# A change to a kernel

A Trainium2 kernel in raw Bass. Each change is traced through the code before it is run; then its result is given, and at the end why.

## The inputs

From the reference program:

~~~python
D_MODEL = 1024
BATCH = 1
SEQ = 512
DEPTH = 1
FOX_HEADS = 8
FOX_HEAD_DIM = 64
FOX_WIDTH = FOX_HEADS * FOX_HEAD_DIM
DIFF_HEADS = 4
DIFF_QK_DIM = 64
DIFF_V_DIM = 2 * DIFF_QK_DIM
DIFF_WIDTH = DIFF_HEADS * DIFF_V_DIM
BRANCH_WIDTH = 512
N_BRANCHES = 2
BLOCK_Q = 128
ROPE_THETA = 10000.0
NORM_EPS = 1e-6
SUBLN_EPS = 1e-5
SPLIT_SIZES = [
    FOX_WIDTH,
    FOX_WIDTH,
    FOX_WIDTH,
    FOX_HEADS,
    FOX_WIDTH,
    DIFF_HEADS * 2 * DIFF_QK_DIM,
    DIFF_HEADS * 2 * DIFF_QK_DIM,
    DIFF_WIDTH,
    DIFF_WIDTH,
    N_BRANCHES * D_MODEL,
]
N_IN = sum(SPLIT_SIZES)
SPLIT_POINTS = [int(v) for v in np.cumsum(SPLIT_SIZES)[:-1]]
MEM_LEN = 256
A_HEADS = 8
A_HEAD_DIM = 64
A_WIDTH = A_HEADS * A_HEAD_DIM
MOBA_BLOCK = 256
MOBA_TOPK = 3
Q_BLOCK = 128
G_HEADS = 4
G_WIDTH = D_MODEL - A_WIDTH
G_HEAD_V = G_WIDTH // G_HEADS
G_KEY_WIDTH = G_WIDTH // 2
G_HEAD_K = G_KEY_WIDTH // G_HEADS
G_GATE_RANK = 16
G_GATE_NORM = 16.0
G_CHUNK = 64
X_HEADS = 4
def setup_inputs(seed=0):
    out = dict(first_inputs(seed))
    for name, value in second_inputs(seed + 1).items():
        if name != "x":
            out[name + "_2"] = value
    return out
def setup_inputs(seed=0):
    import zlib
    import numpy as np
    out = dict(_drawn_inputs(seed))
    spreads = {}
    factors = {'b_gate_2': 3.925,
     'g_norm_2': 4.151,
     'norm_xattn_2': 8.0,
     'norm_mem_2': 8.0,
     'norm_mlp_2': 6.568}
    for name, (base, spread) in spreads.items():
        noise = np.random.default_rng([zlib.crc32(name.encode()), seed]).standard_normal(out[name].shape)
        drawn = base * np.exp(spread * noise) if base else spread * noise
        out[name] = __import__('jax').numpy.asarray(drawn.astype(out[name].dtype))
    for name, factor in factors.items():
        out[name] = (out[name] * factor).astype(out[name].dtype)
    return out
~~~

## The kernel

This version passes the check below. Parts that the changes do not touch are left out, as marked.

~~~python
from contextlib import ExitStack
import math
import numpy as np
import concourse.bass as bass
from concourse import mybir
F32 = mybir.dt.float32
F32R = mybir.dt.float32r
BF16 = mybir.dt.bfloat16
I32 = mybir.dt.int32
ALU = mybir.AluOpType
ACT = mybir.ActivationFunctionType
AX = mybir.AxisListType.X
P = 128
T = 512
NT = T // P
D = 1024
KT = D // P
MEM = 256
HD = 64
FF_CHUNKS = 4
# ... lines 21 to 28 left out
BIAS_COLS = 384
LEVELS = [64, 32, 16, 8, 4, 2, 1]
HALF = 1024
SLOTS = 4
# ... lines 33 to 35 left out
class Plan:
    def __init__(self):
        self.halves, self.groups = {}, {}
        self.half_name, self.half_last_step = [], []
        self.group_step, self.kind, self.act_n, self.dve_n = [], [], [], []
        self.steps = 0
    def half(self, name, n=1):
# ... lines 43 to 55 left out
    def t_halves(self, name, kind, n=1):
        for _ in range(n):
            self.group(name, kind)
            self.half(name)
    def m_quarters(self, name, kind, pairs=1, tiles=NT):
        for _ in range(pairs):
            for _ in range(3):
                self.steps += 1
                self.half(name)
            self.group(name, kind, tiles)
            self.half(name)
# ... lines 67 to 70 left out
    def attention(self, name, kind, tiles, per_head, filling):
        for m in range(tiles + 5):
            if fill_ends(filling, m) is not None:
                at = filling_at(filling, m)
                phase, groups = FILLING[filling][at.unit][0], FILLING[filling][at.unit][4]
# ... lines 76 to 82 left out
FILLING = {"fox": [("qa", 2, 0, 4, 2), ("ka", 2, 8, 4, 2), ("za", 0, 16, 5, 4)],
# ... lines 84 to 90 left out
        self.unit, self.group, self.part, self.place = unit, group, part, place
def filling_at(attention, m):
    place = 0
    for u, (_, _, first, span, groups) in enumerate(FILLING[attention]):
        if first <= m < first + groups * span:
            group, part = divmod(m - first, span)
# ... lines 97 to 111 left out
def make_plan():
# ... lines 113 to 123 left out
    for _ in range(4):
        p.t_halves("gates", "A", 4)
        for _ in range(2):
            p.group("gates", "D", 2)
            p.half("gates")
    p.m_quarters("out1", "AD", 2)
# ... lines 130 to 137 stand in the diff
        p.group("levels", "D", 4)
        if lev % 2 == 1:
            p.t_halves("rg", "A")
    p.group("gla_pv", "A", 4)
    p.group("gnorm", "A", 4)
# ... lines 143 to 156 left out
PLAN = make_plan()
S0 = {"fox": 0, "diff": 32, "moba": 64, "x": 96}
R0 = {"norm1": 0, "fox": 8, "diff": 40, "mix": 56, "moba": 64, "mem": 96, "nx": 100, "x": 108, "nmlp": 124}
# ... lines 160 to 162 left out
N0 = {"norm1": 0, "mix": 4, "mem": 8, "nx": 10, "nmlp": 14, "final": 18, "post": 22}
def shape_constants():
    half = HD // 2
# ... lines 166 to 173 left out
    one_hot = (np.arange(32)[:, None] == bucket[None, :]).astype(np.float32)
# ... lines 175 to 179 left out
    def __init__(self, half=0, step=0, act=0, dve=0):
        self.half, self.step, self.act, self.dve = half, step, act, dve
HERE = Offsets()
def gate_offsets(i):
    return Offsets(half=i * 12, step=i * 16, act=i * 8, dve=i * 8)
def mlp_offsets(i):
    return Offsets(half=i * 16, step=i * 22, act=i * 8, dve=i * 16)
def two_blocks_kernel(nc, a, out):
# ... lines 188 to 199 left out
    G, K_, ST, AN, DN = PLAN.groups, PLAN.kind, PLAN.group_step, PLAN.act_n, PLAN.dve_n
    U, LAST = PLAN.halves, PLAN.half_last_step
    with ExitStack() as ctx:
        def region(*sets):
# ... lines 204 to 211 left out
            ctx.enter_context(nc.sbuf_tensor(f"region_of_{sets[0][0][0]}", [P, (size + 31) // 32 * 8], F32))
            return made
        def sb(name, shape, dt):
            return ctx.enter_context(nc.sbuf_tensor(name, shape, dt))
        def sem(name):
            return ctx.enter_context(nc.semaphore(name))
        w_raw = [sb(f"w_raw{i}", [P, HALF], F32) for i in range(2)]
        w_hi = [sb(f"w_hi{i}", [P, HALF], F32R) for i in range(SLOTS)]
        w_lo = [sb(f"w_lo{i}", [P, HALF], F32R) for i in range(SLOTS)]
        B = {}
# ... lines 222 to 257 left out
        ident = sb("ident", [P, P], F32)
        flip = sb("flip", [P, P], F32R)
        ones = sb("ones", [P, P], F32)
        bias_c = sb("bias_c", [P, 256], F32R)
        ident_b = sb("ident_b", [P, P], BF16)
# ... lines 263 to 265 left out
        b_forget = sb("b_forget", [P, 1], F32)
        g_subln = sb("g_subln", [P, 1], F32)
        b_gate = sb("b_gate", [P, 2], F32)
        g_gain = sb("g_gain", [P, 1], F32)
        rp_table = sb("rp_table", [P, 8], F32)
# ... lines 271 to 282 left out
        lin = ctx.enter_context(nc.psum_tensor("lin", [P, 4, T], F32))
        sc = ctx.enter_context(nc.psum_tensor("sc", [P, 2, T], F32))
        tr = ctx.enter_context(nc.psum_tensor("tr", [P, 2, T], F32))
        w_loaded = [sem(f"w_loaded{i}") for i in range(2)]
# ... lines 287 to 293 stand in the diff
        consts_made = sem("consts_made")
        small_in = sem("small_in")
        x_in_s = [sem(f"x_in{t}") for t in range(NT)]
        sq_done = sem("sq_done")
        var_done = sem("var_done")
        rstd_done = sem("rstd_done")
# ... lines 300 to 302 left out
        tr_lo = sem("tr_lo")
# ... lines 304 to 313 left out
        small_in2 = sem("small_in2")
        gain_in = [sem(f"gain_in{i}") for i in range(6)]
# ... lines 316 to 343 left out
        gla_in = sem("gla_in")
# ... lines 345 to 354 left out
        u_lo_s = sem("u_lo_s")
        final_ready = sem("final_ready")
        out_done = sem("out_done")
        def as_f32(ap):
            return ap.bitcast(F32)
        def blocks(buf, slot, i):
            base = buf[:, slot, P * i:P * i + P]
            return bass.AP(base.tensor, base.offset, [list(base.ap[0]), [PT_STRIDE, i + 1], [1, P]])
        def diagonal(buf, slot):
            return buf[:, slot, :].rearrange("p (a b) -> p a b", b=P)[:, 0:13:4, :]
# ... lines 365 to 370 stand in the diff
            return w[r:r + 256, c:c + T].rearrange("(k p) n -> p k n", p=P)
        def source(name, n):
            if name in ("fa", "qa", "ka", "za", "qb", "kb", "zb"):
                return t_source(w_in, C1[name] + P * n)
            if name in ("glr", "qg", "kg", "rg", "qa2", "ka2"):
                return t_source(w_in_2, C2["glr" if name == "glr" else name[0:2]] + P * n)
            if name in ("kx", "xq"):
                return t_source(w_xkv if name == "kx" else w_xq, P * n)
            if name in ("out2g", "out2"):
                return m_source(w_out_2, (T if name == "out2g" else 0) + 256 * (n % 2), T * (n // 2))
            if name in ("xo_a", "xo_b"):
                return m_source(w_xo, (0 if name == "xo_a" else T) + 256 * (n % 2), T * (n // 2))
            w, c0 = {"va": (w_in, C1["va"]), "vb": (w_in, C1["vb"]), "out1": (w_out, 0), "vg": (w_in_2, C2["vg"]),
                     "va2": (w_in_2, C2["va"]), "vx": (w_xkv, D)}[name]
            return m_source(w, 256 * (n % 4), c0 + T * (n // 4))
# ... lines 386 to 395 stand in the diff
        assert gate_offsets(1).half % SLOTS == 0 and mlp_offsets(1).half % SLOTS == 0
        block = ctx.enter_context(nc.Block())
        @block.sync
        def _(sp):
            def load_half(u, src, off=None):
                if u >= 2:
                    split_done(sp, u - 2, off or HERE)
                if off is not None:
                    sp.sem_inc(w_slot_free, 1)
                k, n = src.shape[1], src.shape[2]
                dst = w_raw[u % 2][:, :].rearrange("p (k n) -> p k n", k=k)
# ... lines 407 to 413 stand in the diff
                for c in range(2):
                    for n, w, c0 in ((0, w_in, C1["gA"]), (1, w_in, C1["gB"]), (2, w_branch, 0)):
                        for h in range(2):
                            cols = bass.ds(i * 512 + (c0 + 256 * c + P * h), P)
                            load_half(U["gates"][6 * c + 2 * n + h], w[:, cols].rearrange("(k p) n -> p k n", p=P), off)
            for u in range(U["out1"][0], U["mlp"][0]):
                load_half(u, source(*PLAN.half_name[u]))
            with sp.Fori(0, FF_CHUNKS) as i:
# ... lines 422 to 425 left out
                for j in range(2):
                    for q in range(4):
                        rows = bass.ds(i * D + 256 * q, 256)
                        src = w_down[rows, T * j:T * j + T].rearrange("(k p) n -> p k n", p=P)
                        load_half(U["mlp"][8 + 4 * j + q], src, off)
            for t in range(NT):
                sp.wait_ge(final_ready, t + 1)
                sp.dma_start(x_out[:, t, :], B["x_res"][:, t, :]).then_inc(out_done, 16)
            sp.wait_ge(out_done, 16 * NT)
            sp.wait_ge(x1_parked, 16 * NT)
            sp.wait_ge(beta_out, 32)
        @block.gpsimd
        def _(pool):
            own = [0]
            def link(ins):
                own[0] += 1
                ins.then_inc(pool_self, 1)
                pool.wait_ge(pool_self, own[0])
            def root(n):
                pool.wait_ge(var_done, n + 1)
                pool.tensor_tensor(rstd[:, n:n + 1], var[:, n:n + 1], minus_half[:, :], ALU.pow)\
                    .then_inc(rstd_done, 1)
# ... lines 448 to 454 stand in the diff
            for buf, sign, base in ((ident[:, :], -1, 0), (flip[:, :], 1, 1 - P), (ident_b[:, :], -1, 0)):
                link(pool.affine_select(out=buf, in_=as_f32(buf) if buf.dtype == F32R else buf, compare_op=ALU.not_equal, fill=1.0,
                                        base=base, pattern=[[sign, P]], channel_multiplier=1))
            pool.affine_select(out=future_b[:, :], in_=future_b[:, :], compare_op=ALU.is_ge, fill=FAR, base=0,
# ... lines 459 to 474 stand in the diff
                    own, other = 64 * head, 64 - 64 * head
                    pool.tensor_copy(B["k_hh"][other:other + 64, 2 * c + head, :],
                                     B["k_hh"][own:own + 64, 2 * c + head, :]).then_inc(k_twice, 1)
# ... lines 478 to 491 left out
            for c in range(8):
# ... lines 493 to 496 left out
                pool.tensor_tensor(t_b, t_b, B["rope_s"][:, :], ALU.mult).then_inc(rot_mul, 1)
# ... lines 498 to 515 left out
            pool.wait_ge(lin_step, ST[G["out1"][7]])
# ... lines 517 to 519 left out
            pool.wait_ge(tr_done, R0["mix"] + 8)
# ... lines 521 to 523 left out
            pool.wait_ge(lin_step, ST[G["gla_pv"][3]])
# ... lines 525 to 539 left out
        def _(pe):
            def bank(g, cols=T):
                return lin[:, g % 4, 0:cols]
            def claim(g, off=HERE):
                k = g - 4
                if k < 0:
                    return
                if "D" in K_[k]:
                    pe.wait_ge(dve_evac, DN[k] + off.dve)
                else:
                    pe.wait_ge(act_evac, AN[k] + off.act)
            def three(o, lh, ll, rh, rl, start, stop):
                pe.matmul(o, lh, rh, start=start, stop=False)
                pe.matmul(o, lh, rl, start=False, stop=False)
                return pe.matmul(o, ll, rh, start=False, stop=stop)
            def slots(u, k):
                return (b[u % SLOTS][:, :].rearrange("p (k n) -> p k n", k=k) for b in (w_hi, w_lo))
            def t_product(name, n, k0, k1, rh, rl, off=HERE, cols=T):
                g, u = G[name][n], U[name][n]
                if k0 == 0:
                    claim(g, off)
                    split_done(pe, u, off)
                wh, wl = slots(u, KT)
                for k in range(k0, k1):
                    mm = three(bank(g, cols), wh[:, k, :], wl[:, k, :], rh[:, k, 0:cols], rl[:, k, 0:cols],
# ... lines 565 to 570 stand in the diff
                    pe.wait_ge(dve_evac, DN[G["subln"][3]] - 3 + first + off.dve)
                else:
                    claim(g, off)
                split_done(pe, u, off)
                wh, wl = slots(u, KT)
                for k in range(KT):
                    mm = three(bank(g), wh[:, k, :], wl[:, k, :], hh[:, k, :], hl[:, k, :], k == 0, k == KT - 1)
                mm.then_inc(lin_step, 1)
            def m_product(name, n, k0, k1, lh, ll, first_k=0, ready=lambda k: None):
# ... lines 580 to 582 left out
                for k in range(k0, k1):
                    if k % 2 == 0:
                        split_done(pe, u + k // 2)
                    wh, wl = slots(u + k // 2, 2)
                    ready(k)
                    f = first_k + k
                    mm = three(bank(g), lh[:, f, c], ll[:, f, c], wh[:, k % 2, :], wl[:, k % 2, :], k == 0, k == 3)
                if k1 == 4:
                    mm.then_inc(lin_step, 1)
            def t_groups(name, n0, n1, rh, rl, **kw):
                for n in range(n0, n1):
                    t_product(name, n, 0, KT, rh, rl, **kw)
            def branch_half(u, g, off):
                split_done(pe, u, off)
                wh, wl = slots(u, KT)
                for br in range(2):
                    claim(g + br, off)
                    pe.wait_ge(y_lo_s, 4 * br + 4)
                    for k in range(4 * br, 4 * br + 4):
                        mm = three(bank(g + br), wh[:, k, :], wl[:, k, :], B["y_hi"][:, k, :], B["y_lo"][:, k, :],
                                   k % 4 == 0, k % 4 == 3)
                    mm.then_inc(lin_step, 1)
            def m_quarters(name, u0, g0, lh, ll, off=HERE, tiles=NT, ready=lambda kh: None):
                u, g = U[name][u0], G[name][g0]
                for q in range(4):
                    if q % 2 == 0:
                        ready(q // 2)
                    split_done(pe, u + q, off)
                    wh, wl = slots(u + q, 2)
                    for t in range(tiles):
                        if q == 0:
                            claim(g + t, off)
                        for k in range(2):
                            c = slice(P * t, P * t + P)
                            f = 2 * q + k
                            mm = three(bank(g + t), lh[:, f, c], ll[:, f, c], wh[:, k, :], wl[:, k, :],
                                       f == 0, f == 7)
                        if q == 3 or t == tiles - 1:
                            mm.then_inc(lin_step, 1)
            def turn_tile(name, t, src):
                pe.wait_ge(h_ready, H0[name] + t + 1)
                for half in range(2):
                    r = R0[name] + 2 * t + half
                    if r >= 2:
                        pe.wait_ge(tr_lo, r - 1)
                    for b in range(4):
                        c = P * (4 * half + b)
                        mm = pe.transpose(tr[:, r % 2, P * b:P * b + P], src[:, c:c + P], ident[:, :])
                    mm.then_inc(tr_done, 1)
            def turn_probs(r, src, n):
                if r >= 2:
                    pe.wait_ge(tr_lo, r - 1)
                for j in range(n):
                    mm = pe.transpose(tr[:, r % 2, P * j:P * j + P], src(j), ident[:, :])
                mm.then_inc(tr_done, 1)
# ... lines 638 to 654 left out
            def stacked_values(g, g_v, r, h):
                claim(g)
                pe.wait_ge(dve_evac, DN[g_v])
                pe.wait_ge(tr_lo, r)
                for j in range(NT):
# ... lines 660 to 663 left out
                    mm = pe.matmul(o, v, B["pt_lo"][:, h % 2, c], start=False, stop=(j == NT - 1))
                mm.then_inc(lin_step, 1)
            def attention(name, tiles, scores, turn, values):
                for m in range(tiles + 5):
# ... lines 668 to 672 left out
                    if at is not None:
                        phase, n0, _, span, _ = FILLING[name][at.unit]
                        if phase == "out2g":
                            ready = (lambda k: pe.wait_ge(y_lo_s, 9 + k)) if at.place == 4 else (lambda k: None)
                            m_product(phase, n0 + at.group, 4 * at.part // span, 4 * (at.part + 1) // span,
                                      B["yg_hi"], B["yg_lo"], ready=ready)
                        elif phase == "xo_a":
                            if at.place == 4:
                                pe.wait_ge(dve_evac, DN[G["x_pv"][3]])
                            m_product(phase, n0 + at.group, 0, 4, hh, hl)
                        else:
                            t_product(phase, n0 + at.group, KT * at.part // span, KT * (at.part + 1) // span, hh, hl)
# ... lines 685 to 697 stand in the diff
            def fox_scores(m):
                h, i = m // 4, m % 4
                if i == 0:
                    heads_ready("qa", "ka", h, 0)
# ... lines 702 to 723 left out
            def diff_values(h):
                g = G["diff_pv"][h]
                claim(g)
                pe.wait_ge(tr_lo, R0["diff"] + 4 * h + 4)
                for j in range(NT):
                    c = slice(T * j, T * j + T - P * j)
                    v = B["v_hl"][:, j, :]
                    mm = three(lin[:, g % 4, P * j:T], v[:, P * h:P * h + P], v[:, T + P * h:T + P * h + P],
                               B["pt_hi"][:, h % 2, c], B["pt_lo"][:, h % 2, c], j == 0, j == NT - 1)
                mm.then_inc(lin_step, 1)
            attention("diff", 16, diff_scores, diff_turn, diff_values)
            for h in range(4):
# ... lines 736 to 738 left out
                pe.matmul(bank(g), ones[:, :], B["t_sq"][:, h % 2, :], start=True, stop=True).then_inc(lin_step, 1)
            with pe.Fori(0, 2) as it:
                off = gate_offsets(it)
                for c in range(2):
                    for n in range(4):
                        gate_group(U["gates"][6 * c + n], G["gates"][8 * c + n], n if c == 0 else None, off)
                    for n in range(2):
# ... lines 746 to 769 stand in the diff
                rows = slice(HD * (h % 2), HD * (h % 2) + HD)
                kd, kx, qe = B["g_kd"][rows, h // 2, :], B["g_kx"][rows, h // 2], B["g_qe"][rows, h // 2, :]
                own = [kd[:, P * j:P * j + P] for j in range(3)]
                for part, pairs in enumerate(([(own[0], 1), (kx[:, 0], 2), (kx[:, 1], 3)],
# ... lines 774 to 776 left out
                    for n, (key, i) in enumerate(pairs):
                        mm = pe.matmul(lin[:, g % 4, P * n:P * n + P], key, qe[:, P * i:P * i + P],
                                       start=True, stop=True)
                    mm.then_inc(lin_step, 1)
            for lev in range(len(LEVELS) + 1):
                for h in range(4):
# ... lines 783 to 790 left out
                    for t in range(NT):
                        c = slice(P * t, P * t + P)
                        mm = pe.matmul(lin[:, g % 4, c], key[:, c], query[:, c], start=True, stop=True)
                    mm.then_inc(lin_step, 1)
                if lev % 2 == 1:
                    t_product("rg", lev // 2, 0, KT, hh, hl)
            for h in range(4):
# ... lines 798 to 801 left out
                for j in range(NT):
                    mm = pe.matmul(lin[:, g % 4, P * j:T], B["g_v"][:, j, P * h:P * h + P],
                                   B["g_a"][:, h, T * j:T * j + T - P * j], start=(j == 0), stop=(j == NT - 1))
                mm.then_inc(lin_step, 1)
            for h in range(4):
# ... lines 807 to 809 left out
                pe.matmul(bank(g), ones[:, :], B["g_d"][:, 0, h % 2, :], start=True, stop=True).then_inc(lin_step, 1)
# ... lines 811 to 830 left out
            for n in range(8):
                m_product("out2", n, 0, 4, B["y_hi"], B["y_lo"],
                          ready=(lambda k: pe.wait_ge(y_lo_s, 13 + k)) if n == 0 else (lambda k: None))
# ... lines 834 to 836 left out
            pe.wait_ge(tr_lo, R0["mem"] + 4)
# ... lines 838 to 842 left out
            pe.wait_ge(tr_lo, R0["nx"] + 8)
            t_groups("xq", 0, 4, hh, hl)
            def x_scores(m):
# ... lines 846 to 850 left out
                for kk in range(2):
                    f = 2 * h + kk
                    c = slice(P * i, P * i + P)
                    mm = three(sc[:, s % 2, 0:MEM], B["xq_hi"][:, f, c], B["xq_lo"][:, f, c], B["xk_hi"][:, f, :],
                               B["xk_lo"][:, f, :], kk == 0, kk == 1)
                mm.then_inc(s_done, 1)
# ... lines 857 to 859 left out
            def x_values(h):
                pe.wait_ge(tr_lo, R0["x"] + 4 * h + 4)
                for dv in range(2):
                    g = G["x_pv"][2 * h + dv]
                    claim(g)
                    for j in range(2):
                        c = slice(256 * h + P * dv, 256 * h + P * dv + P)
                        k = slice(T * j, T * j + T)
                        mm = three(bank(g), B["xv_hi"][:, j, c], B["xv_lo"][:, j, c], B["xpt_hi"][:, h % 2, k],
                                   B["xpt_lo"][:, h % 2, k], j == 0, j == 1)
                    mm.then_inc(lin_step, 1)
            attention("x", 16, x_scores, x_turn, x_values)
# ... lines 872 to 886 stand in the diff
            def link(ins):
                own[0] += 1
                ins.then_inc(act_self, 1)
                act.wait_ge(act_self, own[0])
            def step(g, off=HERE):
                act.wait_ge(lin_step, ST[g] + off.step)
# ... lines 893 to 896 left out
            def split_hi(u, off=None):
                raw_ready(act, u, off)
                slot_free(act, u, off)
                act.activation(w_hi[u % SLOTS][:, :], w_raw[u % 2][:, :], ACT.Copy).then_inc(w_hi_s, 1)
            def next_hi(name, n, off=None):
                split_hi(U[name][n] + SLOTS, off)
            def load(dst, src, s):
                act.dma_start(dst, src).then_inc(s, 16)
# ... lines 905 to 912 stand in the diff
                act.activation(junk, x, ACT.Square, accum_out=sumsq[:, n, half:half + 1]).then_inc(sq_done, 1)
            def turned_hi(r, out):
                act.wait_ge(tr_done, r + 1)
                act.activation(out, tr[:, r % 2, :].rearrange("p (b c) -> p b c", b=4), ACT.Copy).then_inc(tr_hi, 1)
            def turned_tile_hi(name, t, buf):
# ... lines 918 to 959 left out
            def lower_half(g, tmp):
                act.activation(tmp, lin[64:128, g % 4, :], ACT.Copy).then_inc(act_evac, 1)
            def soft_log(x, t1, t2, done):
                link(act.activation(t1, x, ACT.Abs))
                link(act.activation(t2, t1, ACT.Exp, scale=-1.0))
                act.activation(t1, t2, ACT.Ln, bias=ones[0:t1.shape[0], 0:1]).then_inc(done, 1)
            def copy_lin(g, out, scale=1.0):
                step(g)
                act.activation(out, bank(g), ACT.Copy, scale=scale).then_inc(act_evac, 1)
            def head_roots(g0, y, sq, root, eps, free):
# ... lines 970 to 973 left out
                for h in range(4):
                    step(g0 + h)
                    if h >= 2:
# ... lines 977 to 1000 stand in the diff
            soft_log(B["y_0"][0:8, 0, :], B["y_0"][0:8, 1, :], B["y_0"][0:8, 2, :], fa_ln)
            next_hi("fa", 0)
            def queries_hi(name, c):
# ... lines 1004 to 1025 left out
            def causal_exps(name, r0):
                def f(m):
                    i, n = m % 4, P * (m % 4 + 1)
                    if m >= 4:
                        act.wait_ge(tr_done, R0[name] + m - 3)
# ... lines 1031 to 1102 left out
            def split_y(n, k):
                if n < 8:
                    act.wait_ge((ya_gated, yb_gated)[k // 4], k % 4 + 1)
                src = B["y_0"][:, k, :] if k < 4 else B["y_1"][:, k - 4, :]
# ... lines 1107 to 1141 left out
            def out_tile(j, t):
# ... lines 1143 to 1145 left out
                act.activation(B["junk_y"][:, :], bank(g), ACT.Square,
                               accum_out=sumsq[:, N0["post"] + t, j:j + 1]).then_inc(act_evac, 1)
# ... lines 1148 to 1153 left out
            for n in range(NT + 4):
# ... lines 1155 to 1162 left out
                if 0 <= n - 2 < NT:
# ... lines 1164 to 1166 left out
                    act.dma_start(x1_dram[:, t, :], B["x_m"][:, t, :]).then_inc(x1_parked, 16)
                if 0 <= n - 4 < NT:
                    turned_tile_hi("mix", n - 4, B["h_hi"])
            act.wait_ge(beta_ready, 1)
            act.dma_start(bias_dram[0:8, :], as_f32(B["beta_hi"][0:8, :])).then_inc(beta_out, 16)
            act.dma_start(bias_dram[8:16, :], as_f32(B["beta_lo"][0:8, :])).then_inc(beta_out, 16)
            act.wait_ge(beta_out, 32)
            with nc.allow_non_contiguous_dma(reason="overlapping rows: entry (p, c) is distance entry 1 + p + c"):
                first = 0
                for place in bias_places:
                    n = place.shape[1] // 256
                    src = bass.AP(bias_dram.tensor, first * BIAS_COLS + 1, [[1, P], [BIAS_COLS, n], [1, 256]])
                    act.dma_start(as_f32(place).rearrange("p (h c) -> p h c", h=n), src).then_inc(bias_in, 16)
                    first += n
            step(G["glr"][0])
            act.activation(B["g_lr"][0:16, :], lin[0:16, G["glr"][0] % 4, :], ACT.Copy).then_inc(act_evac, 1)
            next_hi("glr", 0)
# ... lines 1184 to 1194 stand in the diff
                act.activation(d, d, ACT.Exp).then_inc(ge_done, 1)
            for n in range(2):
                act.wait_ge(gd_done, n + 1)
                act.activation(B["g_d"][:, n], B["g_d"][:, n], ACT.Exp).then_inc(ge_done, 1)
# ... lines 1199 to 1209 left out
            for h in range(4):
                g = G["cross"][2 * h]
                step(g)
                act.activation(B["g_a"][:, h, P:4 * P], lin[:, g % 4, 0:3 * P], ACT.Copy).then_inc(act_evac, 1)
# ... lines 1214 to 1341 left out
                    turned_tile_hi("nmlp", n - 2, B["h_hi"])
            def mlp_chunk(it, ahead):
                off = mlp_offsets(it)
                for c in range(8):
                    g = G["mlp"][c]
                    act.wait_ge(lin_step, ST[g] + off.step)
                    act.wait_ge(dve_evac, (DN[g - 2] if c >= 2 else DN[G["mlp"][0] - 1]) + off.dve)
                    act.activation(B["relu"][:, c % 2, :], bank(g), ACT.Relu).then_inc(act_evac, 1)
                    act.wait_ge(dve_evac, DN[g] + off.dve)
                    act.activation(B["u_hi"][:, c, :], B["u_f"][:, c % 2, :], ACT.Copy).then_inc(u_hi_s, 1)
# ... lines 1352 to 1361 left out
        def _(dve):
            own = [0]
            def link(ins):
                own[0] += 1
                ins.then_inc(dve_self, 1)
                dve.wait_ge(dve_self, own[0])
# ... lines 1368 to 1374 stand in the diff
            def bank(g, cols=T):
                return lin[:, g % 4, 0:cols]
            def after_scalar(g, off=HERE):
                dve.wait_ge(act_evac, AN[g] + off.act)
            def variance(n, halves=1, done=var_done):
                src = sumsq[:, n, 0:1]
                if halves == 2:
                    link(dve.tensor_tensor(src, src, sumsq[:, n, 1:2], ALU.add))
                dve.tensor_scalar(var[:, n:n + 1], src, 1.0 / D, EPS, ALU.mult, ALU.add).then_inc(done, 1)
            def normed(name, t, out, x, gain):
                if t >= 2:
                    dve.wait_ge(tr_done, R0[name] + 2 * (t - 1))
                dve.wait_ge(rstd_done, N0[name] + t + 1)
                n = N0[name] + t
                dve.scalar_tensor_tensor(out, x, rstd[:, n:n + 1], gain, ALU.mult, ALU.mult).then_inc(h_ready, 1)
            def turned_tile_lo(name, t, hi, lo):
                for half in range(2):
# ... lines 1392 to 1394 left out
                    dve.tensor_tensor(lo[:, k, c], tr[:, r % 2, :].rearrange("p (b c) -> p b c", b=4),
                                      as_f32(hi[:, k, c]), ALU.subtract).then_inc(tr_lo, 1)
# ... lines 1397 to 1415 left out
            def row_max(s, n):
                dve.wait_ge(s_done, s + 1)
                dve.reduce_max(neg_max[:, s:s + 1], sc[:, s % 2, 0:n], AX, negate=True).then_inc(s_max, 1)
# ... lines 1419 to 1453 left out
            def soft_sum(x, t1, done, ready):
                dve.wait_ge(done, ready)
                link(dve.scalar_tensor_tensor(x, x, 0.0, t1, ALU.min, ALU.subtract))
            def v_heads(name):
# ... lines 1458 to 1460 left out
                for t in range(NT):
                    after_scalar(g0 + t)
                    v = B["v_hl"][:, t, :].rearrange("p (h s d) -> p h s d", h=8, s=2)
                    dve.tensor_tensor(v[:, :, 1, :], bank(g0 + t).rearrange("p (h d) -> p h d", h=8),
                                      as_f32(v[:, :, 0, :]), ALU.subtract).then_inc(dve_evac, 1)
                next_lo(name, 3)
            def head_norms(g0, y, root):
                for h in range(4):
                    after_scalar(g0 + h)
                    link(dve.reciprocal(root[:, h % 2, :], root[:, h % 2, :]))
                    dve.tensor_tensor(y[:, h, :], y[:, h, :], root[:, h % 2, :], ALU.mult).then_inc(y_norm, 1)
            def split_y(n, k):
                src = B["y_0"][:, k, :] if k < 4 else B["y_1"][:, k - 4, :]
                dve.wait_ge(y_hi_s, n + 1)
                if 8 <= n < 12:
                    lo_part(B["yg_lo"][:, k - 4, :], src, B["yg_hi"][:, k - 4, :]).then_inc(y_lo_s, 1)
# ... lines 1477 to 1493 stand in the diff
            link(dve.tensor_scalar(g_subln[:, :], g_subln[:, :], 1.0 - LAM_INIT, None, ALU.mult))
            dve.wait_ge(small_in2, 16 * 4)
            pairs = B["lam_v"][:, :, :].rearrange("p (a b) d -> p a b d", b=2)
            link(dve.tensor_tensor(pairs[:, :, 0, :], pairs[:, :, 0, :], pairs[:, :, 1, :], ALU.mult))
# ... lines 1498 to 1505 left out
            dve.wait_ge(h_ready, H0["norm1"] + 4)
            dve.memset(f_one, 1.0)
            dve.tensor_scalar(fx, lin[0:8, g % 4, :], b_forget[0:8, :], None, ALU.add).then_inc(dve_evac, 1)
# ... lines 1509 to 1534 left out
            for c in range(4):
                y = B["y_0"][:, c, :]
                dve.tensor_tensor(y, y, B["y_1"][:, c, :], ALU.mult).then_inc(ya_gated, 1)
# ... lines 1538 to 1601 left out
            with dve.Fori(0, 2) as it:
                off = gate_offsets(it)
                for c in range(2):
                    for n in range(4):
                        next_lo("gates", 6 * c + n, off)
                    for n in range(2):
# ... lines 1608 to 1618 left out
                        dve.tensor_tensor(B["m_lo"][:, tile, :], B["t_c"][:, n:n + 1, :],
                                          as_f32(B["m_hi"][:, tile, :]), ALU.subtract).then_inc(mg_lo, 1)
# ... lines 1621 to 1623 left out
            dve.wait_ge(gain_in[1], 16)
            dve.wait_ge(gain_in[2], 16)
            dve.wait_ge(x_again, 16 * NT)
            def gained(j, t):
                g, c = G["out1"][4 * j + t], slice(T * j, T * j + T)
                after_scalar(g)
                dve.tensor_tensor(B["y_m"][:, t, c], bank(g), B["gain"][:, 0, c], ALU.mult).then_inc(dve_evac, 1)
# ... lines 1631 to 1636 left out
            for n in range(NT + 4):
# ... lines 1638 to 1650 left out
                if 0 <= n - 2 < NT:
                    dve.wait_ge(sq_done, Q0["mix"] + n - 1)
# ... lines 1653 to 1657 left out
                    turned_tile_lo("mix", n - 4, B["h_hi"], B["h_lo"])
# ... lines 1659 to 1661 left out
            dve.tensor_scalar(B["beta"][0:8, :], lin[0:8, g % 4, 0:BIAS_COLS], B["g_x"][0:8, 0, 0:1], None,
                              ALU.subtract).then_inc(dve_evac, 1)
            dve.wait_ge(dve_evac, DN[g])
            link(dve.memset(B["beta"][0:8, 257:BIAS_COLS], FAR))
            link(dve.tensor_copy(B["beta_hi"][0:8, :], B["beta"][0:8, :]))
            lo_part(B["beta_lo"][0:8, :], B["beta"][0:8, :], B["beta_hi"][0:8, :]).then_inc(beta_ready, 1)
# ... lines 1668 to 1673 stand in the diff
                dve.tensor_scalar(B["g_x"][:, dt, :], bank(g), b_gate[:, dt:dt + 1], None, ALU.add)\
                    .then_inc(dve_evac, 1)
            soft_sum(B["g_x"][:, :, :], B["g_d"][:, 0], gla_ln, 1)
            link(dve.tensor_scalar(B["g_x"][:, :, :], B["g_x"][:, :, :], 1.0 / 16.0, None, ALU.mult))
# ... lines 1678 to 1684 left out
            def level_distance(lev):
# ... lines 1686 to 1692 left out
                dve.tensor_tensor(d_second, second, middle, ALU.subtract).then_inc(gd_done, 1)
            def level_operands(lev):
# ... lines 1695 to 1700 left out
                dve.tensor_tensor(z_first, e_first, halves(B["g_k"][:, :, :], s)[0], ALU.mult)
                dve.tensor_tensor(z_second, e_second, halves(B["g_q"][:, :, :], s)[1], ALU.mult).then_inc(gz_done, 1)
# ... lines 1703 to 1713 left out
            for dt in range(2):
                ins = dve.tensor_tensor(B["g_d"][:, 0, dt, :].rearrange("p (n c) -> p n c", c=P),
                                        last[:, dt].to_broadcast([P, NT, P]), b4[:, dt], ALU.subtract)
# ... lines 1717 to 1724 stand in the diff
            for dt in range(2):
                kd, kx = B["g_kd"][:, dt, :], B["g_kx"][:, dt]
                link(dve.tensor_scalar(kx[:, 0, :], kd[:, 0:P], g_tail[:, dt, 1:2], None, ALU.mult))
                dve.tensor_scalar(kx[:, 1, :], kx[:, 0, :], g_tail[:, dt, 2:3], None, ALU.mult)
                ins = dve.tensor_scalar(kx[:, 2, :], kd[:, P:2 * P], g_tail[:, dt, 2:3], None, ALU.mult)
# ... lines 1730 to 1732 left out
            dve.wait_ge(gla_in, 48)
# ... lines 1734 to 1896 left out
                    turned_tile_lo("nmlp", n - 2, B["h_hi"], B["h_lo"])
# ... lines 1898 to 1933 left out
def kernel(**inputs):
# ... lines 1935 to 1942 left out
    tensors["bias_dram"] = nc.dram_tensor("bias_dram", (16, BIAS_COLS), F32, kind="Internal").ap()
# ... lines 1944 to 1947 left out
~~~

## The check

Each version is built for the chip and then run in the instruction-level simulator with its race detector on. The run must end, and the outputs must be finite and agree with the reference within bounds. A version can fail by a data race, a semaphore race, a deadlock, NaN or inf, wrong values, a read of memory that it has not written, or a refusal by the build. The simulator fills memory that was never written with NaN and refuses most reads of bytes that still belong to an earlier tile.

## Change 1, to the kernel above

~~~diff
--- before.py
+++ after.py
@@ -130,8 +130,9 @@
     p.group("bias", "D")
     p.t_halves("glr", "A")
     p.t_halves("qg", "A", 2)
+    p.t_halves("kg", "A")
     p.group("gup", "D", 2)
-    p.t_halves("kg", "A", 2)
+    p.t_halves("kg", "A")
     p.m_quarters("vg", "A")
     p.group("cross", "A", 8)
     for lev in range(len(LEVELS) + 1):
@@ -287,7 +288,8 @@
         w_slot_free = sem("w_slot_free")
         w_hi_s = sem("w_hi_s")
         w_lo_s = sem("w_lo_s")
-        w_first_s = sem("w_first_s")
+        ones_made = sem("ones_made")
+        gain_spread = sem("gain_spread")
         lin_step = sem("lin_step")
         act_evac = sem("act_evac")
         dve_evac = sem("dve_evac")
@@ -365,6 +367,8 @@
         bias_places = [B["bias_a"][:, :], B["bias_b"][:, :], c_row[:, :], bias_c[:, :]]
         bias_16 = [place[:, 256 * n:256 * n + 256] for place in bias_places for n in range(place.shape[1] // 256)]
         fox_tmp = B["px"][:, P_COLS:P_COLS + 2 * T].rearrange("p (s t) -> p s t", s=2)
+        def column(name):
+            return a[name].rearrange("l d -> d l")
         def t_source(w, c0):
             return w[:, c0:c0 + P].rearrange("(k p) n -> p k n", p=P)
         def m_source(w, r, c):
@@ -386,10 +390,7 @@
         def raw_ready(engine, u, off=None):
             engine.wait_ge(w_loaded[u % 2], 16 * (u // 2 + 1) + (off or HERE).half * 8)
         def split_done(engine, u, off=HERE):
-            if u == 0:
-                engine.wait_ge(w_first_s, 1)
-            else:
-                engine.wait_ge(w_lo_s, u + off.half)
+            engine.wait_ge(w_lo_s, u + 1 + off.half)
         def slot_free(engine, u, off=None):
             if u >= SLOTS:
                 engine.wait_ge(lin_step, LAST[u - SLOTS] + (off or HERE).step)
@@ -407,7 +408,17 @@
                 sp.dma_start(dst, src).then_inc(w_loaded[u % 2], 16)
             for t in range(NT):
                 sp.dma_start(B["x_m"][:, t, :], x_in[:, t, :]).then_inc(x_in_s[t], 16)
-            for u in range(U["gates"][0]):
+            for u in range(2):
+                load_half(u, source(*PLAN.half_name[u]))
+            for n, name in enumerate(("lambda_q1", "lambda_k1", "lambda_q2", "lambda_k2")):
+                sp.dma_start(B["lam_v"][:, n, :], a[name][0:1, :].partition_broadcast(P)).then_inc(small_in2, 16)
+            with nc.allow_non_contiguous_dma(reason="one column of a few hundred bytes each"):
+                sp.dma_start(b_forget[0:8, :], column("b_forget")).then_inc(small_in, 16)
+                sp.dma_start(g_subln[:, :], column("g_subln")).then_inc(small_in, 16)
+                sp.dma_start(b_gate[:, :], a["b_gate_2"].rearrange("l (t p) -> p (l t)", p=P)).then_inc(small_in, 16)
+                sp.dma_start(g_gain[:, :], column("g_norm_2")).then_inc(small_in, 16)
+            sp.dma_start(rp_table[0:32, :], a["rp_table_2"]).then_inc(small_in, 16)
+            for u in range(2, U["gates"][0]):
                 load_half(u, source(*PLAN.half_name[u]))
             with sp.Fori(0, 2) as i:
                 off = gate_offsets(i)
@@ -448,7 +459,9 @@
             def normalise(v, s, p):
                 pool.wait_ge(s_rec, v + 1)
                 pool.tensor_scalar(p, p, rden[:, s:s + 1], 1.0, ALU.mult, ALU.mult).then_inc(s_norm, 1)
-            for buf, value in ((ident[:, :], 0.0), (as_f32(flip[:, :]), 0.0), (ones[:, :], 1.0), (ident_b[:, :], 0.0),
+            pool.memset(ones[:, :], 1.0).then_inc(ones_made, 1)
+            pool.wait_ge(ones_made, 1)
+            for buf, value in ((ident[:, :], 0.0), (as_f32(flip[:, :]), 0.0), (ident_b[:, :], 0.0),
                                (future_b[:, :], 0.0), (as_f32(c_row[:, :]), 0.0), (minus_half[:, :], -0.5),
                                (eps_n[:, 0:1], SUBLN_EPS), (eps_n[:, 1:2], EPS)):
                 link(pool.memset(buf, value))
@@ -459,16 +472,12 @@
                                pattern=[[-1, P]], channel_multiplier=1).then_inc(consts_made, 1)
             for t in range(NT):
                 root(N0["norm1"] + t)
-            raw_ready(pool, 0)
-            link(pool.tensor_scalar(w_hi[0][:, :], w_raw[0][:, :], 1.0, 1.0, ALU.mult, ALU.mult))
-            pool.tensor_tensor(w_lo[0][:, :], w_raw[0][:, :], as_f32(w_hi[0][:, :]), ALU.subtract)\
-                .then_inc(w_first_s, 1)
             def empty_rows(n):
                 for head in range(2):
                     rows = slice(64 - 64 * head, 128 - 64 * head)
                     pool.memset(as_f32(B["k_l"][rows, head:8:2, :]), 0.0).then_inc(k_empty, 1)
                     pool.wait_ge(k_empty, 2 * n + head + 1)
-            pool.wait_ge(w_first_s, 1)
+            pool.wait_ge(rstd_done, N0["norm1"] + 4)
             empty_rows(0)
             def keys_twice(n, c):
                 for head in range(2):
@@ -565,6 +574,30 @@
                                k == 0, k == KT - 1)
                 if k1 == KT:
                     mm.then_inc(lin_step, 1)
+            def t_part(name, n, part, rh, rl, off=HERE):
+                g, u = G[name][n], U[name][n]
+                if part == 0:
+                    claim(g, off)
+                    split_done(pe, u, off)
+                wh, wl = slots(u, KT)
+                c = slice(256 * part, 256 * part + 256)
+                for k in range(KT):
+                    mm = three(lin[:, g % 4, c], wh[:, k, :], wl[:, k, :], rh[:, k, c], rl[:, k, c], k == 0, k == KT - 1)
+                if part == 1:
+                    mm.then_inc(lin_step, 1)
+            def turn_and_start(norm, src, groups, turns, between=lambda: None):
+                for t in range(2):
+                    turn_tile(norm, t, src(t))
+                pe.wait_ge(tr_lo, R0[norm] + 4)
+                for i, (name, n) in enumerate(groups):
+                    t_part(name, n, 0, B["h_hi"], B["h_lo"])
+                    for t in range(2, 4):
+                        if turns[t - 2] == i:
+                            turn_tile(norm, t, src(t))
+                between()
+                pe.wait_ge(tr_lo, R0[norm] + 8)
+                for name, n in groups:
+                    t_part(name, n, 1, B["h_hi"], B["h_lo"])
             def gate_group(u, g, first, off):
                 if first is not None:
                     pe.wait_ge(act_evac, AN[g - 4] + off.act)
@@ -685,13 +718,14 @@
                     if values_head(m) is not None:
                         values(values_head(m))
             pe.wait_ge(consts_made, 1)
-            for t in range(NT):
-                turn_tile("norm1", t, B["h_m"][:, t % 2, :])
-            pe.wait_ge(tr_lo, R0["norm1"] + 8)
+            pe.wait_ge(gain_in[0], 16)
+            for j in range(2):
+                mm = pe.matmul(sc[:, j, :], ones[0:1, :], B["gain"][0:1, 0, T * j:T * j + T], start=True, stop=True)
+            mm.then_inc(gain_spread, 1)
+            turn_and_start("norm1", lambda t: B["h_m"][:, t % 2, :], [("fa", 0), ("qa", 0)], (0, 1))
             hh, hl = B["h_hi"], B["h_lo"]
-            t_groups("fa", 0, 1, hh, hl)
-            for name in ("qa", "ka"):
-                t_groups(name, 0, 2, hh, hl)
+            t_groups("qa", 1, 2, hh, hl)
+            t_groups("ka", 0, 2, hh, hl)
             m_quarters("va", 0, 0, hh, hl)
             pe.wait_ge(c_ready, 1)
             pe.wait_ge(k_empty, 2)
@@ -746,24 +780,23 @@
                         branch_half(U["gates"][6 * c + 4 + n], G["gates"][8 * c + 4 + 2 * n], off)
             for j in range(2):
                 m_quarters("out1", 4 * j, 4 * j, B["m_hi"], B["m_lo"], ready=lambda kh: pe.wait_ge(mg_lo, 4 * kh + 4))
-            for t in range(NT):
-                turn_tile("mix", t, B["h_m"][:, t % 2, :])
-            g = G["bias"][0]
-            claim(g)
-            pe.wait_ge(gla_in, 48)
-            pe.wait_ge(small_in, 16 * 5)
-            pe.matmul(lin[0:8, g % 4, 0:BIAS_COLS], rp_table[0:32, :], B["one_hot"][0:32, :], start=True, stop=True)\
-                .then_inc(lin_step, 1)
-            pe.wait_ge(tr_lo, R0["mix"] + 8)
-            t_groups("glr", 0, 1, hh, hl)
-            t_groups("qg", 0, 2, hh, hl)
+            def bias_row():
+                g = G["bias"][0]
+                claim(g)
+                pe.wait_ge(gla_in, 48)
+                pe.wait_ge(small_in, 16 * 5)
+                pe.matmul(lin[0:8, g % 4, 0:BIAS_COLS], rp_table[0:32, :], B["one_hot"][0:32, :], start=True, stop=True)\
+                    .then_inc(lin_step, 1)
+            turn_and_start("mix", lambda t: B["h_m"][:, t % 2, :], [("glr", 0), ("qg", 0), ("qg", 1)], (1, 2),
+                           bias_row)
+            t_groups("kg", 0, 1, hh, hl)
             pe.wait_ge(act_evac, AN[G["glr"][0]])
             for dt in range(2):
                 g = G["gup"][dt]
                 claim(g)
                 pe.matmul(bank(g), B["g_up"][0:16, P * dt:P * dt + P], B["g_lr"][0:16, :], start=True, stop=True)\
                     .then_inc(lin_step, 1)
-            t_groups("kg", 0, 2, hh, hl)
+            t_groups("kg", 1, 2, hh, hl)
             m_quarters("vg", 0, 0, hh, hl)
             pe.wait_ge(gz_done, 1)
             for h in range(4):
@@ -872,15 +905,17 @@
             pe.wait_ge(dve_evac, DN[G["x_pv"][7]])
             for n in range(8):
                 m_product("xo_b", n, 0, 4, hh, hl, first_k=4)
-            for t in range(NT):
-                turn_tile("nmlp", t, B["h_m2"][:, t % 2, :])
-            pe.wait_ge(tr_lo, R0["nmlp"] + 8)
-            with pe.Fori(0, FF_CHUNKS) as it:
+            def mlp_down(it, off):
+                for j in range(2):
+                    m_quarters("mlp", 8 + 4 * j, 8 + 4 * j, B["u_hi"], B["u_lo"], off,
+                               ready=lambda kh: pe.wait_ge(u_lo_s, it * 8 + (4 * kh + 4)))
+            turn_and_start("nmlp", lambda t: B["h_m2"][:, t % 2, :], [("mlp", n) for n in range(4)], (0, 1))
+            t_groups("mlp", 4, 8, hh, hl)
+            mlp_down(0, HERE)
+            with pe.Fori(1, FF_CHUNKS) as it:
                 off = mlp_offsets(it)
                 t_groups("mlp", 0, 8, hh, hl, off=off)
-                for j in range(2):
-                    m_quarters("mlp", 8 + 4 * j, 8 + 4 * j, B["u_hi"], B["u_lo"], off,
-                           ready=lambda kh: pe.wait_ge(u_lo_s, it * 8 + (4 * kh + 4)))
+                mlp_down(it, off)
         @block.scalar
         def _(act):
             own = [0]
@@ -905,8 +940,6 @@
             def row(name):
                 return a[name][0:1, :].partition_broadcast(P) if len(a[name].shape) == 2 else \
                     a[name].rearrange("(o d) -> o d", o=1).partition_broadcast(P)
-            def column(name):
-                return a[name].rearrange("l d -> d l")
             def square_sum(q, n, x, junk, half=0):
                 if q > 0:
                     act.wait_ge(sq_done, q)
@@ -977,24 +1010,19 @@
                         act.wait_ge(y_norm, free + h - 1)
                     act.activation(root[:, h % 2, :], bank(g0 + h), ACT.Sqrt, scale=1.0 / P, bias=eps)\
                         .then_inc(act_evac, 1)
-            load(B["gain"][:, 0, :], row("g_pre"), gain_in[0])
-            for n, name in enumerate(("lambda_q1", "lambda_k1", "lambda_q2", "lambda_k2")):
-                load(B["lam_v"][:, n, :], row(name), small_in2)
-            with nc.allow_non_contiguous_dma(reason="one column of a few hundred bytes each"):
-                load(b_forget[0:8, :], column("b_forget"), small_in)
-                load(g_subln[:, :], column("g_subln"), small_in)
-                load(b_gate[:, :], a["b_gate_2"].rearrange("l (t p) -> p (l t)", p=P), small_in)
-                load(g_gain[:, :], column("g_norm_2"), small_in)
-            load(rp_table[0:32, :], a["rp_table_2"], small_in)
-            act.wait_ge(consts_made, 1)
+            load(B["gain"][0:1, 0, :], a["g_pre"][0:1, :] if len(a["g_pre"].shape) == 2 else
+                 a["g_pre"].rearrange("(o d) -> o d", o=1), gain_in[0])
+            act.wait_ge(ones_made, 1)
             link(act.activation(lam_e[:, 0:1], ones[:, 0:1], ACT.Square))
             for t in range(NT):
                 act.wait_ge(x_in_s[t], 16)
                 square_sum(Q0["norm1"] + t, N0["norm1"] + t, B["x_m"][:, t, :], B["junk"][:, :])
             for t in range(NT):
                 turned_tile_hi("norm1", t, B["h_hi"])
-                if t >= 1:
-                    split_hi(t)
+                if t % 2 == 0:
+                    split_hi(t // 2)
+            for u in range(2, 4):
+                split_hi(u)
             act.wait_ge(lam_ready, 1)
             act.activation(lam_e[:, :], lam_d[:, :], ACT.Exp).then_inc(lam_exp, 1)
             act.wait_ge(dve_evac, DN[G["fa"][0]])
@@ -1184,11 +1212,12 @@
             for c in range(2):
                 copy_lin(G["qg"][c], B["g_q"][:, c, :], HD ** -0.5)
                 next_hi("qg", c)
+            copy_lin(G["kg"][0], B["g_k"][:, 0, :])
+            next_hi("kg", 0)
             act.wait_ge(dve_evac, DN[G["gup"][1]])
             soft_log(B["g_x"][:, :, :], B["g_d"][:, 0], B["g_d"][:, 1], gla_ln)
-            for c in range(2):
-                copy_lin(G["kg"][c], B["g_k"][:, c, :])
-                next_hi("kg", c)
+            copy_lin(G["kg"][1], B["g_k"][:, 1, :])
+            next_hi("kg", 1)
             def level_exp(lev):
                 act.wait_ge(gd_done, lev + 3)
                 d = B["g_d"][:, lev % 2]
@@ -1368,7 +1397,7 @@
             def step(g, off=HERE):
                 dve.wait_ge(lin_step, ST[g] + off.step)
             def split_lo(u, off=None):
-                dve.wait_ge(w_hi_s, u + (off or HERE).half)
+                dve.wait_ge(w_hi_s, u + 1 + (off or HERE).half)
                 lo_part(w_lo[u % SLOTS][:, :], w_raw[u % 2][:, :], w_hi[u % SLOTS][:, :]).then_inc(w_lo_s, 1)
             def next_lo(name, n, off=None):
                 split_lo(U[name][n] + SLOTS, off)
@@ -1477,17 +1506,20 @@
                 else:
                     lo_part(B["y_lo"][:, k, :], src, B["y_hi"][:, k, :]).then_inc(y_lo_s, 1)
             dve.wait_ge(consts_made, 1)
-            dve.wait_ge(gain_in[0], 16)
             for n in range(NT + 2):
                 if n < NT:
                     dve.wait_ge(sq_done, Q0["norm1"] + n + 1)
                     variance(N0["norm1"] + n)
                 if 0 <= n - 1 < NT:
                     t = n - 1
-                    normed("norm1", t, B["h_m"][:, t % 2, :], B["x_m"][:, t, :], B["gain"][:, 0, :])
+                    if t == 0:
+                        dve.wait_ge(gain_spread, 1)
+                    normed("norm1", t, B["h_m"][:, t % 2, :], B["x_m"][:, t, :], sc[:, :, :].rearrange("p a b -> p (a b)"))
                 if 0 <= n - 2 < NT:
                     turned_tile_lo("norm1", n - 2, B["h_hi"], B["h_lo"])
-            for u in range(1, 4):
+                    if n % 2 == 0:
+                        split_lo((n - 2) // 2)
+            for u in range(2, 4):
                 split_lo(u)
             dve.tensor_tensor(pick[:, :], ident[:, 0:8], ident[:, 32:40], ALU.add)
             dve.wait_ge(small_in, 16 * 5)
@@ -1668,6 +1700,7 @@
             next_lo("glr", 0)
             for c in range(2):
                 next_lo("qg", c)
+            next_lo("kg", 0)
             for dt in range(2):
                 g = G["gup"][dt]
                 step(g)
@@ -1717,8 +1750,7 @@
             ins.then_inc(gd_done, 1)
             dve.tensor_copy(B["g_d"][:, 1], B["g_b"][:, :, :]).then_inc(gd_done, 1)
             dve.wait_ge(act_evac, AN[G["kg"][1]])
-            for c in range(2):
-                next_lo("kg", c)
+            next_lo("kg", 1)
             dve.wait_ge(ge_done, 3)
             dve.tensor_tensor(B["g_qe"][:, :, :], B["g_d"][:, 1], B["g_q"][:, :, :], ALU.mult)
             link(dve.tensor_tensor(B["g_kd"][:, :, :], B["g_d"][:, 0], B["g_k"][:, :, :], ALU.mult))
~~~

### Trace

1. Hunks, in order.
- Plan: group order becomes glr, qg0, qg1, kg0, gup0, gup1, kg1. The order of halves stays.
- Semaphores: `w_first_s` goes; `ones_made` and `gain_spread` come.
- `column` moves. `split_done` becomes `w_lo_s >= u + 1 + off.half`.
- sync: halves 0 and 1, then nine small loads (`small_in`, `small_in2`), then the rest.
- gpsimd: `ones` memset first; the half 0 split is removed; `empty_rows` waits on `rstd_done`.
- PE: `t_part` and `turn_and_start`; gain broadcast into `sc`; norm1, mix and nmlp restructured; MLP chunk 0 peeled.
- ScalarE: one-row gain load; splits 0 and 1 between turned tiles; kg0 moved.
- VectorE: `split_lo` waits u + 1; gain read from `sc`; splits and kg moved.

2. Split counts. Formerly gpsimd made half 0, so after half u `w_lo_s` was u. Now ScalarE and VectorE make every half, so after half u both semaphores are u + 1. `split_lo` waits `u + 1`, and `split_done` waits `u + 1 + off.half`. For u = 0, 1 and 5 the needs are 1, 2 and 6. With gate trip 1, `off.half` is 12 and twelve more splits have happened. `raw_ready(act, 0)` waits 16 on `w_loaded[0]`. Half 2 overwrites `w_raw[0]` after `split_done(sp, 0)`, that is `w_lo_s >= 1`, which follows both readers. The counts agree.

3. Does the start deadlock? ScalarE runs hi(tile 0), split 0, hi(1), hi(2), split 1, hi(3), splits 2 and 3. VectorE at n=2 does normed(1), lo(0), split_lo(0); n=3 does normed(2), lo(1); n=4 does normed(3), lo(2), split_lo(1); n=5 does lo(3). PE turns tiles 0 and 1, waits `tr_lo` 4, and starts fa with `w_lo_s` 1, met at n=2. It then turns tile 2 (`turns` = (0, 1)). qa0 waits `w_lo_s` 2, which needs lo(2) and hi(2); both need only tile 2, already turned. `normed(3)` waits `tr_done` 4, met by tile 1. Tile 3 needs `tr_lo` 5 and 6, met by lo(2). No cycle. Splits 2 and 3 need loads gated by `w_lo_s` 1 and 2.

4. Half-bank products. `three(lin[:, g % 4, c], ...)` takes 256 columns, reading `rh[:, k, c]`. Part 0 reads columns 0:256 of `h_hi` and `h_lo`, filled once `tr_lo` is R0 + 4; ScalarE writes 256:512 meanwhile, disjoint bytes. Does part 1's `start` spoil part 0? The Trainium skill's PSUM page says it clears bits of the whole bank but not data. Part 0 was already closed at k = 7 and is not added to again. Its data stays.
`lin_step` rises only in part 1, fa then qa0, in plan order. Neither ScalarE nor VectorE reads those banks before the step.

5. Gain broadcast. `ones[0:1, :]` and `B["gain"][0:1, 0, ...]` give K=1, M=128, N=512, one bank each for j = 0, 1. PE waits `consts_made` and `gain_in[0]` 16. `ones` is written before `ones_made`, and gpsimd itself waits on it before the rest, so `consts_made` covers it. The second matmul increments `gain_spread`; matmuls complete in order. VectorE waits for it before t=0. Its view is [P, 1024] over two banks; the Advanced page permits one instruction to read several banks. The other tensor, `x_m`, is in SBUF, so only one tensor input is from PSUM.
When is `sc` rewritten? The first fox scores come after PE waited `tr_lo` 8, and earlier for `h_ready` of tile 3, raised by the last normed. The WAR is ordered.

6. Small loads. `small_in` gets b_forget, g_subln, b_gate, g_gain and rp_table: 80, and VectorE and PE wait `16 * 5`. `small_in2` gets four: 64, waited as `16 * 4`. Both waits are for the full total, so partial completion cannot meet them. They sit behind only loads 0 and 1, which have no wait. `column` is now defined before the block. The lambda inputs are sliced as two-dimensional; their shapes are not printed, while their neighbours use `"l d -> d l"`.

7. Initial waits lost. ScalarE now waits `ones_made` rather than `consts_made`; its first use reads only `ones`. Later `eps_n` readers follow `tr_done`, which PE raises after `consts_made`. gpsimd's `empty_rows` waits `rstd_done` 4, its own fourth root, itself behind `var_done` 4 and hence all square sums. The removed block added only the raw load of half 0 to that ordering.

8. Mix. Let bias be group b, glr b+1, qg0 b+2, qg1 b+3: four distinct banks. Bias is now issued after the three part 0 products but before any part 1, so the `lin_step` order is bias, glr, qg0, qg1, as in the plan. The claims reach back to out1 groups 4 to 7, which the mix norm has consumed. VectorE evacuates bias after its tile loop, which needs only the four turns PE issues before `bias_row`. Turns (1, 2) put tile 2 after qg0 and tile 3 after qg1.
Must the splits of glr, qg0 and qg1 precede lo(2)? They are `next_hi`/`next_lo` of out1, in left-out lines; not decided here.

9. kg order. kg0 is b+4 and claims bias; gup0 b+5 claims glr; gup1 b+6 claims qg0; kg1 b+7 claims qg1. ScalarE evacuates glr, qg0, qg1, kg0, then waits gup1, makes the logs, then kg1: AN order holds. VectorE takes bias, gup0, gup1. Could `next_lo("kg", 0)` before gup block? It needs kg0's step on PE, which needs bias evacuated, earlier on VectorE. It splits vg2; sync loads that after vg0, the split made by qg0's `next`. PE's gup needs only glr evacuated. kg1's weights were split by glr's `next`. vg3 waits for kg1's `next`, after VectorE's distances, which need `gla_ln`, raised before kg1 is copied. No circle.
The vg claims are kg0, gup0, gup1 and kg1, each evacuated. `g_k[:, 0]` is written earlier; what shares its region is left out.

10. nmlp. mlp0 to mlp3 claim xo_b 4 to 7 and take four banks and four weight slots. Tiles 2 and 3 are turned after mlp0 and mlp1. mlp4 claims mlp0 after its part 1, so ScalarE's chunk can proceed. Chunk 0 uses `HERE` and u_lo values 4 and 8; the loop runs 1 to 3 with `it * 8`, giving 12 and 16 at trip 1 and 28 and 32 at trip 3. Steps, halves and evacuations per chunk are unchanged. The xo_b splits are again left out.

11. Weighing. No printed line gives a fault. The riskiest new access is VectorE's gain read from `sc`, closed by `gain_spread` before it and by `h_ready`/`tr_lo` before the first score. What stays open is the unseen place of the splits before the mix and nmlp turns (a possible deadlock) and region sharing. The forecast is a pass.

Verdict before the run: it passes the check (chance of passing: 79 in 100).

### Result

The version passed the check.

## Why change 1 passed

A near version deadlocked:

~~~text
DeadlockException: Deadlock detected!
simulate(): machine quiescent with 25 timeline(s) still parked — deadlock:
  core 0 I-275: parked on SemWait { wait: SyncWait { sync_type: semaphore, id: 104, ant_name: Some("w_lo_s"), wait_mode: sem_ge_imm, wait_value: Some(70), wait_reg: None }, receive_overhead_ns: 0 }
  core 0 I-3304: parked on SemWait { wait: SyncWait { sync_type: semaphore, id: 109, ant_name: Some("dve_evac"), wait_mode: sem_ge_imm, wait_value: Some(58), wait_reg: None }, receive_overhead_ns: 12 }
[cut]
~~~

From that version to this one:

~~~diff
--- before.py
+++ after.py
@@ -788,6 +788,7 @@
                 pe.matmul(lin[0:8, g % 4, 0:BIAS_COLS], rp_table[0:32, :], B["one_hot"][0:32, :], start=True, stop=True)\
                     .then_inc(lin_step, 1)
-            turn_and_start("mix", lambda t: B["h_m"][:, t % 2, :], [("glr", 0), ("qg", 0), ("qg", 1), ("kg", 0)], (1, 3),
+            turn_and_start("mix", lambda t: B["h_m"][:, t % 2, :], [("glr", 0), ("qg", 0), ("qg", 1)], (1, 2),
                            bias_row)
+            t_groups("kg", 0, 1, hh, hl)
             pe.wait_ge(act_evac, AN[G["glr"][0]])
             for dt in range(2):
~~~

The most fragile place is the order of the bias matmul against the groups started early on the half-filled `h_hi`. In plan order bias is group b, then glr, qg0, qg1 and kg0 at b+4. `bank` uses `g % 4`, so kg0 reuses the bias bank, and `claim` makes PE wait for `dve_evac` at the count of group g - 4, which is bias.

`turn_and_start` calls `between()`, here `bias_row`, only after every part 0. This version passes just glr, qg0 and qg1, whose claims reach out1 groups 5 to 7. Bias is then issued, and `t_groups("kg", 0, 1, hh, hl)` follows it.

The near version had `("kg", 0)` in the list, with turns (1, 3). PE reached kg0's claim before `bias_row`, so it waited for the evacuation of a product that stood behind that wait in its own program. Tile 3's turn stood behind it too, so VectorE could not leave its tile loop. The `dve_evac` wait for 58 is likely that claim. The `w_lo_s` wait for 70 is likely a consequence, since VectorE had stopped. The message names neither line.

The deciding rule comes from the code: a bank's previous group must be issued on PE before the claim that waits for its evacuation.

On a chip. No chip run of this version is shown, and a pass in the simulator leaves that open.

The trace in hindsight. The forecast was right. Step 9 decided it, with "kg0 is b+4 and claims bias"; step 8 put bias after only three part 0 products, in four distinct banks.

Step 6 has one false phrase: "They sit behind only loads 0 and 1". The sync program also issues the four `x_m` loads first; none of the six has a wait, so the conclusion stands. Step 9 also has one: "PE's gup needs only glr evacuated". The claim of gup1 waits for qg0 as well, as the same step says; ScalarE evacuates qg0 without waiting for any gup product, so no circle follows.

Steps 8 and 10 left the splits before the mix and nmlp turns to left-out lines. The pass settles that they do not deadlock in the simulator. It also shows no fault from the region sharing left open in step 9.

To carry over. When products are started early over rotating PSUM banks, list the bank owner each claim waits for, and check that the owner's matmul is issued earlier on the same engine, callbacks placed between the parts included.
